# A change to a kernel

A Trainium2 kernel in Tile. Each change is traced through the code before it is run; then its result is given, and at the end why.

## The inputs

From the reference program:

~~~python
D_MODEL = 1024
BATCH = 1
SEQ = 256
DEPTH = 2
D_FF = 2816
NORM_EPS = 1e-5
CONV_W = 3
HEAD_SIZE = 64
N_HEADS = D_MODEL // HEAD_SIZE
D_DECAY_LORA = 64
D_AAA_LORA = 64
D_MV_LORA = 32
D_GATE_LORA = 160
GN_EPS = 64e-5
N_MIX = 6
N_CONV = (DEPTH + 1) // 2
N_RWKV = DEPTH // 2
N_VRES = max(N_RWKV - 1, 0)
kernel_name = "hybrid_shortconv_rwkv7_macaron"
_drawn_inputs = setup_inputs
def setup_inputs(seed: int = 0) -> dict:
    key = jax.random.key(seed)
    ks = iter(jax.random.split(key, 40))
    nrm = lambda shape, scale: jax.random.normal(next(ks), shape, jnp.float32) * scale
    uni = lambda shape, lo, hi: jax.random.uniform(next(ks), shape, jnp.float32, lo, hi)
    D, F, H, N = D_MODEL, D_FF, N_HEADS, HEAD_SIZE
    R = N_RWKV
    return {
        "x": nrm((BATCH, SEQ, D), 1.0),
        "norm_g": 1.0 + nrm((DEPTH, 3, D), 0.02),
        "final_g": 1.0 + nrm((D,), 0.02),
        "ffn_w_gu": nrm((DEPTH, 2, D, 2 * F), D ** -0.5),
        "ffn_w_d": nrm((DEPTH, 2, F, D), F ** -0.5),
        "conv_w_in": nrm((N_CONV, D, 3 * D), D ** -0.5),
        "conv_w": nrm((N_CONV, CONV_W, D), CONV_W ** -0.5),
        "conv_w_out": nrm((N_CONV, D, D), D ** -0.5),
        "rwkv_mu": uni((R, N_MIX, D), 0.0, 1.0),
        "rwkv_w_rkv": nrm((R, 3, D, D), D ** -0.5),
        "rwkv_w0": uni((R, D), -5.0, 1.0),
        "rwkv_w1": nrm((R, D, D_DECAY_LORA), D ** -0.5),
        "rwkv_w2": nrm((R, D_DECAY_LORA, D), 0.1 * D_DECAY_LORA ** -0.5),
        "rwkv_a0": nrm((R, D), 0.1),
        "rwkv_a1": nrm((R, D, D_AAA_LORA), D ** -0.5),
        "rwkv_a2": nrm((R, D_AAA_LORA, D), 0.1 * D_AAA_LORA ** -0.5),
        "rwkv_g1": nrm((R, D, D_GATE_LORA), D ** -0.5),
        "rwkv_g2": nrm((R, D_GATE_LORA, D), D_GATE_LORA ** -0.5),
        "rwkv_k_k": 0.85 + nrm((R, D), 0.02),
        "rwkv_k_a": 1.0 + nrm((R, D), 0.02),
        "rwkv_r_k": nrm((R, H, N), 0.1),
        "rwkv_ln_w": 1.0 + nrm((R, D), 0.02),
        "rwkv_ln_b": nrm((R, D), 0.02),
        "rwkv_w_o": nrm((R, D, D), D ** -0.5),
        "rwkv_v0": 1.0 + nrm((N_VRES, D), 0.1),
        "rwkv_v1": nrm((N_VRES, D, D_MV_LORA), D ** -0.5),
        "rwkv_v2": nrm((N_VRES, D_MV_LORA, D), 0.1 * D_MV_LORA ** -0.5),
    }
def setup_inputs(seed=0):
    import zlib
    import numpy as np
    out = dict(_drawn_inputs(seed))
    spreads = {}
    factors = {'final_g': 21.532,
     'rwkv_w1': 8.0,
     'rwkv_w2': 8.0,
     'rwkv_a0': 2.925,
     'rwkv_a1': 4.096,
     'rwkv_a2': 3.281,
     'rwkv_k_k': 200.0,
     'rwkv_k_a': 6.442,
     'rwkv_ln_w': 58.918,
     'rwkv_ln_b': 61.254}
    for name, (base, spread) in spreads.items():
        noise = np.random.default_rng([zlib.crc32(name.encode()), seed]).standard_normal(out[name].shape)
        drawn = base * np.exp(spread * noise) if base else spread * noise
        out[name] = __import__('jax').numpy.asarray(drawn.astype(out[name].dtype))
    for name, factor in factors.items():
        out[name] = (out[name] * factor).astype(out[name].dtype)
    return out
~~~

## The kernel

This version passes the check below. Parts that the changes do not touch are left out, as marked.

~~~python
from collections import deque
from contextlib import ExitStack, contextmanager, nullcontext
from types import SimpleNamespace
import concourse.bass as bass
import concourse.tile as tile
from concourse import mybir
from concourse._compat import with_exitstack
from concourse.masks import make_identity
F32 = mybir.dt.float32
F32R = mybir.dt.float32r
AF = mybir.ActivationFunctionType
ALU = mybir.AluOpType
AX = mybir.AxisListType
T = 256
D = 1024
F = 2816
H = 16
KT = D // 128
FT = F // 128
KAPPA = 0.6065306597126334
class Trunk:
    def __init__(self, ctx, tc, bufs):
        self.tc, self.nc = tc, tc.nc
        nc = tc.nc
        self.const = ctx.enter_context(tc.tile_pool(name="const", bufs=1))
        self.rwp = ctx.enter_context(tc.tile_pool(name="rwp", bufs=1))
        self.front = ctx.enter_context(tc.tile_pool(name="front", bufs=1))
        self.dram = ctx.enter_context(tc.tile_pool(name="dram", bufs=1, space=bass.MemoryType.DRAM))
        self.parts, self.to_part, self.to_split, self.to_store = {}, deque(), deque(), deque()
        self.trp = ctx.enter_context(tc.tile_pool(name="trp", bufs=2, space=bass.MemoryType.PSUM))
        self.turn = False
        self.raw_bufs, self.hi_bufs, self.lo_bufs = bufs
        self.fixed = self.const.tile([128, 1298], F32, name="fixed")
# ... lines 34 to 36 left out
        self.x = self.const.tile([128, 2, D], F32, name="x")
        self.nhalf = self.fixed_cols(8)
        nc.gpsimd.memset(self.nhalf, -0.5)
    def load(self, dst, src):
        return self.tc.keep_in_program_order(self.nc.sync.dma_start(dst, src))
    def mm(self, out, lhsT, rhs):
        self.tc.keep_in_program_order(self.nc.tensor.matmul(out, lhsT, rhs, start=True, stop=True))
    def tp(self, out, in_):
        self.tc.keep_in_program_order(self.nc.tensor.transpose(out=out, in_=in_, identity=self.ident))
    def fixed_cols(self, n):
        c0 = self.fixed_used
        self.fixed_used += n
        return self.fixed[:, c0:c0 + n]
    @contextmanager
    def wide_weights(self):
        with self.tc.tile_pool(name="wp", bufs=1, reuse_waits="tile") as self.wp:
            yield
    @contextmanager
    def banks(self, **bufs):
        with self.tc.tile_pool(name="ps", bufs=1, space=bass.MemoryType.PSUM, reuse_waits="tile") as ps:
            self.ps, self.bank_bufs = ps, bufs
            self.mm_tags = deque(bufs)
            yield
    def bank(self, tag, name=None):
        return self.ps.tile([128, 512], F32, tag=tag, name=name or tag, bufs=self.bank_bufs[tag])
    def mm_bank(self, name):
        self.mm_tags.rotate(-1)
        return self.bank(self.mm_tags[-1], name)
    def tr_bank(self, name):
        return self.trp.tile([128, 512], F32, tag="tr", name=name, bufs=2)
    def weights(self, src, shape, name, between=()):
        nc = self.nc
        raw = self.wp.tile(shape, F32, tag="raw", name="raw_" + name, bufs=self.raw_bufs)
        hi = self.wp.tile(shape, F32R, tag="whi", name="hi_" + name, bufs=self.hi_bufs)
        lo = self.wp.tile(shape, F32R, tag="wlo", name="lo_" + name, bufs=self.lo_bufs)
# ... lines 72 to 84 left out
    def product(self, out, xh, xl, wh, wl, start, stop, keep=lambda z: z):
        mm = self.nc.tensor.matmul
        keep(mm(out, xh, wh, start=start, stop=False))
        keep(mm(out, xh, wl, start=False, stop=False))
        keep(mm(out, xl, wh, start=False, stop=stop))
    def split(self, hi, lo, src, keep=lambda z: z):
        keep(self.nc.scalar.copy(hi, src))
        keep(self.nc.vector.tensor_tensor(lo, src, hi.bitcast(F32), ALU.subtract))
    def wide(self, shape, name, tag="xg", bufs=3):
        return self.front.tile(shape, F32, name=name, tag=tag, bufs=bufs)
    def bcast_row(self, row, name):
        g = self.wide([128, D], name, "g", 1)
        for h in range(2):
            hs = slice(h * 512, h * 512 + 512)
            self.load(g[:, hs], row[hs].partition_broadcast(128))
        return g
    def halves(self, t):
        nc, pool = self.nc, self.front
        junk = self.wide([128, D], "junk")
        ss = pool.tile([128, 3], F32, name="ss", tag="ss", bufs=2)
        used = []
        def half(h, c0=0, n=512):
            hs = slice(h * 512 + c0, h * 512 + c0 + n)
            i = len(used)
            used.append(nc.scalar.activation(junk[:, hs], self.x[:, t, hs], AF.Square, accum_out=ss[:, i:i + 1]))
        def rstd():
            ms = pool.tile([128, 2], F32, name="ms", tag="ms", bufs=2)
            if len(used) == 3:
                nc.vector.tensor_tensor(ss[:, 0:1], ss[:, 0:1], ss[:, 1:2], ALU.add)
            n = len(used) - 1
            nc.vector.tensor_scalar(ms[:, 0:1], ss[:, 0:1], 1.0 / D, 1e-5, op0=ALU.mult, op1=ALU.add)
            nc.vector.scalar_tensor_tensor(ms[:, 1:2], ss[:, n:n + 1], 1.0 / D, ms[:, 0:1], ALU.mult, ALU.add)
            rs = pool.tile([128, 1], F32, name="rs", tag="rs", bufs=4)
            self.last_rs = nc.gpsimd.tensor_tensor(rs, ms[:, 1:2], self.nhalf[:, 0:1], ALU.pow)
            return rs
        return half, rstd
    def norm_T(self, g, first=None):
        nc = self.nc
        xh = self.front.tile([128, KT, T], F32R, name="xh")
        xl = self.front.tile([128, KT, T], F32R, name="xl")
# ... lines 125 to 166 left out
    def norm_rows(self):
# ... lines 168 to 171 left out
        after = SimpleNamespace(first=None, late=deque())
        after.ready = [self.narrow(("k", 0, i), "k") for i in range(3)]
        def turn(t):
            out = []
            for h in range(2):
                out.append(self.tr_bank("hT"))
                for j in range(4):
                    nc.tensor.transpose(out=out[h][:, j * 128:(j + 1) * 128],
                                        in_=xn[t][:, h * 512 + j * 128:h * 512 + (j + 1) * 128], identity=self.ident)
            return out
# ... lines 182 to 194 left out
        after.turn = turn
        return step, after
    def project_out(self, ah, al, kt, w_out, alpha, groups, step, out, beside=True, kc=2):
        nc = self.nc
        acc = [[self.mm_bank(f"acc{t}{h}") for h in range(2)] for t in range(2)]
# ... lines 200 to 236 left out
    def ffn_weights(self, w_gu, c=0, kh=0, between=()):
        between = between or (lambda: None,) * (c == 0 and kh == 1)
        wv = w_gu.rearrange("(k p) f -> p k f", p=128)
        return self.weights(tuple(wv[:, 4 * kh:4 * kh + 4, u * F + c * 256:u * F + c * 256 + 256] for u in range(2)),
                            [128, 4, 2, 256], "gu", between)
    def conv_weights(self, w_in, c=0, kh=0):
        between = (lambda: None,) * (c == 0 and kh == 1)
        wv = w_in.rearrange("(k p) f -> p k f", p=128)[:, 4 * kh:4 * kh + 4]
        if c < 4:
            return self.weights(tuple(wv[:, :, u * D + c * 256:u * D + c * 256 + 256] for u in (1, 2)),
                                [128, 4, 2, 256], "ci", between)
        return self.weights(wv[:, :, c * 512 - 4 * 512:c * 512 - 3 * 512], [128, 4, 512], "ci")
    def inner_part(self, normed, ps, ws, t, ks, keep):
        wh, wl = (z.rearrange("p k u f -> p k (u f)") if len(z.shape) == 4 else z for z in ws)
        ts = slice(t * 128, t * 128 + 128)
        for k in ks:
            self.product(ps, normed.xh[:, k, ts], normed.xl[:, k, ts], wh[:, k % 4], wl[:, k % 4],
                         k == 0, k == KT - 1, keep)
# ... lines 255 to 267 left out
    def ffn(self, normed, w_gu, w_d, follow, beside=True, first=0):
        nc, tc = self.nc, self.tc
        with tc.tile_pool(name="ffn", bufs=1, side="right", reuse_waits="tile") as pool, \
                (nullcontext() if normed.ps else self.banks(mm=6)):
            rstd = normed.rstd
            ah = pool.tile([128, FT, T], F32R, name="ah")
            al = pool.tile([128, FT, T], F32R, name="al")
            if normed.ps:
                normed.ready.extend(self.ffn_weights(w_gu, 1, kh) for kh in range(2))
            for c in range(FT // 2):
# ... lines 278 to 282 left out
                for t in range(2):
                    s = pool.tile([128, 256], F32, name="s", tag="s", bufs=2)
# ... lines 285 to 287 left out
                    a = pool.tile([128, 256], F32, name="a", tag="a", bufs=2)
# ... lines 289 to 296 left out
    def conv(self, normed, w_in, cw, w_out, follow):
        nc, tc = self.nc, self.tc
        with tc.tile_pool(name="conv", bufs=1, reuse_waits="tile") as pool, self.banks(mm=6):
            rstd = normed.rstd
            uh = pool.tile([128, KT, T], F32R, name="uh")
            ul = pool.tile([128, KT, T], F32R, name="ul")
            cT = pool.tile([128, KT, T], F32, name="cT")
            project = lambda c: self.inner(normed, "ci", lambda c, kh: self.conv_weights(w_in, c, kh), c)
            for c in range(4):
# ... lines 306 to 308 left out
                for t in range(2):
                    s = pool.tile([128, 256], F32, name="s", tag="s", bufs=2)
                    nc.scalar.activation(s, ps[t][:, 0:256], AF.Copy, scale=rstd[t])
                    z = pool.tile([128, 256], F32, name="z", tag="z", bufs=2)
# ... lines 313 to 316 left out
                for j in range(2):
                    k = 2 * c + j
                    nc.vector.tensor_scalar(cT[:, k], pt[:, j], cw[:, 2, k:k + 1], None, op0=ALU.mult)
                    nc.vector.scalar_tensor_tensor(cT[:, k, 1:], pt[:, j, :T - 1], cw[:, 1, k:k + 1], cT[:, k, 1:],
                                                   ALU.mult, ALU.add)
                    nc.vector.scalar_tensor_tensor(cT[:, k, 2:], pt[:, j, :T - 2], cw[:, 0, k:k + 1], cT[:, k, 2:],
                                                   ALU.mult, ALU.add)
            for c in range(2):
                self.part_some(1)
                ps = project(4 + c)
                b = pool.tile([128, 2, 512], F32, name="b", tag="b", bufs=2)
                for t in range(2):
                    nc.scalar.activation(b[:, t], ps[t], AF.Copy, scale=rstd[t])
                for i in range(2):
                    pt = self.tr_bank("bT").rearrange("p (j t) -> p j t", j=2)
                    for t in range(2):
                        for j in range(2):
                            jj = 2 * i + j
                            nc.tensor.transpose(out=pt[:, j, t * 128:t * 128 + 128],
                                                in_=b[:, t, jj * 128:jj * 128 + 128], identity=self.ident)
                    ks = slice(4 * c + 2 * i, 4 * c + 2 * i + 2)
                    u = pool.tile([128, 2, T], F32, name="u", tag="u", bufs=2)
                    nc.vector.tensor_tensor(u, pt, cT[:, ks], ALU.mult)
                    self.split(uh[:, ks], ul[:, ks], u)
            step, out = follow()
            self.project_out(uh, ul, KT, w_out, 1.0, [1, 1, 2], step, out)
        return out
    def channel_vectors(self, rows, src_list):
# ... lines 345 to 347 left out
        for src in src_list:
            s = src.rearrange("m (k p) -> (m k) p", p=128)
            self.load(v[r0:r0 + s.shape[0]], s)
            r0 += s.shape[0]
        pt = self.tr_bank("cvT")
        nc.tensor.transpose(out=pt[:, :rows], in_=v, identity=self.ident[:rows, :rows])
        vT = self.fixed_cols(rows)
        nc.vector.tensor_copy(vT, pt[:, :rows])
        return vT
    def wkv_constants(self):
        nc = self.nc
        sel = nc.gpsimd.affine_select
        def tri(op):
            m = self.fixed_cols(64)
            nc.gpsimd.memset(m, 1.0)
            for e in range(2):
                r = slice(64 * e, 64 * e + 64)
                sel(out=m[r], in_=m[r], pattern=[[1, 64]], base=0, channel_multiplier=-1, compare_op=op, fill=0.0)
            return m
        self.masks = self.fixed[:, self.fixed_used:self.fixed_used + 128]
        self.strict = tri(ALU.is_gt)
        self.incl = tri(ALU.is_ge)
        self.eye = self.fixed_cols(64)
        nc.gpsimd.tensor_tensor(self.eye, self.incl, self.strict, ALU.subtract)
        self.lev = {}
        for l in (1, 2, 4, 8, 16):
            self.lev[l] = m = self.fixed_cols(64 if l == 1 else 128)
            nc.gpsimd.memset(m, 0.0)
            for e in range(2):
                r = slice(64 * e, 64 * e + 64)
                me = m[r] if l == 1 else m[r, 64 * e:64 * e + 64]
                v = me.rearrange("p (b h r) -> p b h r", h=2, r=l)[:, :, 0]
                nc.gpsimd.memset(v, 1.0)
                nb = 32 // l
                sel(out=v, in_=v, pattern=[[-2 * l, nb], [0, l]], base=-l, channel_multiplier=1,
                    compare_op=ALU.is_ge, fill=0.0)
                sel(out=v, in_=v, pattern=[[2 * l, nb], [0, l]], base=2 * l - 1, channel_multiplier=-1,
                    compare_op=ALU.is_ge, fill=0.0)
                sel(out=me, in_=me, pattern=[[-1, 64]], base=0, channel_multiplier=1,
                    compare_op=ALU.not_equal, fill=1.0)
        self.lev1T = self.fixed_cols(64)
        nc.vector.transpose(self.lev1T, self.lev[1])
        self.cum = self.fixed_cols(128)
        nc.gpsimd.memset(self.cum, 0.0)
        for e in range(2):
            r = slice(64 * e, 64 * e + 64)
            nc.gpsimd.tensor_copy(self.cum[r, r], self.incl[r])
        pt = self.tr_bank("count")
        ones = self.fixed_cols(8)
        nc.gpsimd.memset(ones, 1.0)
        nc.tensor.matmul(pt[:, 0:8], self.cum, ones, start=True, stop=True)
        self.decay = self.fixed_cols(8)
        for i, (m, a) in enumerate(((-KAPPA / 2, 0.0), (KAPPA / 2, 0.0), (-KAPPA / 2, KAPPA / 2))):
            nc.vector.tensor_scalar(self.decay[:, i:i + 1], pt[:, i:i + 1], m, a, op0=ALU.mult, op1=ALU.add)
    def wkv_static(self, pool):
        nc = self.nc
        self.xfix, self.p32 = [], []
        for i in range(2):
            xfix = pool.tile([128, 4, 64], F32, name=f"xfix{i}")
            p32 = pool.tile([128, 4, 64], F32, name=f"p32{i}")
            for z in (xfix, p32):
                nc.gpsimd.tensor_copy(z, self.eye.unsqueeze(1).broadcast_to([128, 4, 64]))
            self.xfix.append(xfix)
            self.p32.append(p32)
    @staticmethod
    def tokens(z, c, e):
        return z[64 * c:64 * c + 64].rearrange("p (q e j) -> p q e j", e=2, j=64)[:, :, e]
    def wkv_inverse(self, pool, u, par):
        nc = self.nc
        x0, p32 = self.xfix[par], self.p32[par]
        all4 = lambda m: m.unsqueeze(1).broadcast_to([128, 4, 64])
        src = None
        def ready(l):
            old = x0 if l == 1 else src[:, :, 1]
            xr = pool.tile([128, 4, 2, 64], F32, name=f"xr{par}", bufs=1) if l > 1 else None
            def rest():
                if l > 2:
                    n = 2 if l < 32 else 1
                    nc.scalar.copy(xr[:, :, 0:n], src[:, :, 0:n])
                elif l == 2:
                    nc.gpsimd.tensor_tensor(xr[:, :, 0], x0, all4(self.lev1T), ALU.mult)
                    nc.scalar.copy(xr[:, :, 1], src[:, :, 1])
            if l < 32:
                pb = pool.tile([128, 4, 64], F32, name=f"pb{par}", bufs=1)
                nc.vector.transpose(pb, old)
                rest()
                if l == 1:
                    nc.vector.tensor_tensor(pb, pb, all4(self.lev[l]), ALU.mult)
                else:
                    pd = pool.tile([128, 4, 2, 64], F32, name=f"pd{par}", bufs=1)
                    nc.vector.tensor_tensor(pd, pb.unsqueeze(2).broadcast_to([128, 4, 2, 64]),
                                            self.lev[l].rearrange("p (e m) -> p e m", e=2).unsqueeze(1).broadcast_to([128, 4, 2, 64]), ALU.mult)
                    pb = pd
            else:
                pb = p32
                for e in range(2):
                    lo, hi = slice(64 * e, 64 * e + 32), slice(64 * e + 32, 64 * e + 64)
                    nc.vector.transpose(pb[hi, :, 0:32], old[lo, :, 32:64])
                rest()
            return pb, xr
        pb, xr = ready(1)
        yield
        for l in (1, 2, 4, 8, 16, 32):
            i0, i1 = 0 if l > 1 else 1, 2 if l < 32 else 1
            src = self.bank("xr").rearrange("p (q i m) -> p q i m", q=4, i=2)
            for q in range(4):
                if 1 < l < 32:
                    self.mm(src[:, q], pb[:, q].rearrange("p e m -> p (e m)"), xr[:, q])
                    continue
                for e in range(2):
                    re = slice(64 * e, 64 * e + 64)
                    rhs = x0[re, q].unsqueeze(1) if l == 1 else xr[re, q, 0:i1]
                    self.mm(src[re, q, i0:i1], pb[re, q], rhs)
            yield
            if l < 32:
                pb, xr = ready(2 * l)
            else:
                u["tt"] = pool.tile([128, 2, 2, 64], F32, name="tt", bufs=2)
                nc.scalar.copy(u["tt"].rearrange("p c q m -> p (c q) m"), src[:, :, 0])
            yield
    def wkv_chunk(self, pool, u, c, first, nxt, y):
        nc = self.nc
        ar, bkt, br, tt, hvu, pc = u["ar"], u["bkt"], u["br"], u["tt"], u["hvu"][c], u["pc"][:, :, c]
        if first:
            for e in range(2):
                nc.gpsimd.memset(hvu[64 * e:64 * e + 64, :, e], 0.0)
        ps = self.bank("ch").rearrange("p (i q m) -> p i q m", i=4, q=2)
        both = [(p, e, slice(64 * e, 64 * e + 64), slice(64 - 64 * e, 128 - 64 * e)) for p in range(2) for e in range(2)]
        halves = both[0:2]
        for p, e, re, ro in both:
            self.mm(ps[re, 0, p], ar[:, c, p, e, 0], hvu[:, p, e])
        for p, e, re, ro in both:
            self.mm(ps[ro, 2, p], ar[:, c, p, e, 1], hvu[:, p, e])
        yield
        rc = pool.tile([128, 2, 64], F32, name="rc", bufs=1)
        nc.scalar.copy(rc, ps[:, 0])
        if nxt is not None and not first:
            hp = pool.tile([128, 2, 64], F32, name="hp", bufs=1)
            for _, e, re, ro in halves:
                nc.gpsimd.tensor_tensor(hp[re], hvu[re, :, e], pc[re].unsqueeze(2).broadcast_to([64, 2, 64]), ALU.mult)
        yield
        for p, e, re, ro in both:
            self.mm(ps[re, 1, p], tt[re, c, p], rc[re, p])
        yield
        for _, e, re, ro in halves:
            (nc.vector.tensor_copy, nc.scalar.copy)[e](hvu[re, :, e], ps[re, 1])
        for _, e, re, ro in halves:
            nc.scalar.copy(self.tokens(y, c, e), ps[ro, 2])
        yield
        if nxt is not None:
            for p, e, re, ro in both:
                self.mm(ps[re, 3, p], bkt[:, c, p, e], hvu[:, p, e])
        for p, e, re, ro in both:
            self.mm(ps[ro, 0, p], br[re, c, p], hvu[re, p, e])
        yield
        if nxt is not None:
            for _, e, re, ro in halves if first else ():
                nc.vector.tensor_tensor(nxt[re, :, e], ps[re, 3], pc[re].unsqueeze(2).broadcast_to([64, 2, 64]), ALU.mult)
            for p, e, re, ro in both:
                if not first:
                    nc.vector.scalar_tensor_tensor(nxt[re, p, e], ps[re, 3, p], pc[re, p:p + 1], hp[re, p], ALU.mult,
                                                   ALU.add)
        for _, e, re, ro in halves:
            yv = self.tokens(y, c, e)
            nc.vector.tensor_tensor(yv, ps[ro, 0], yv, ALU.add)
        yield
    def part_later(self, key, src):
        self.to_part.append((key, src))
    def part_some(self, n):
        nc = self.nc
        while self.to_store:
            key, hl = self.to_store.popleft()
            self.parts[key] = self.dram.tile([128, 2, 512], F32, name="parts_%d" % len(self.parts))
# ... lines 521 to 527 left out
        for _ in range(min(n, len(self.to_part))):
# ... lines 529 to 533 left out
    def part_tile(self, name):
        return self.rwp.tile([128, 2, 512], F32, tag="hl", name=name, bufs=8)
    def narrow(self, key, name):
        hl = self.part_tile("hl_" + name)
        self.load(hl, self.parts[key])
        return hl[:, 0].bitcast(F32R), hl[:, 1].bitcast(F32R)
# ... lines 540 to 557 left out
    def rwkv(self, normed, g, mu, wa1, prm, follow, w_gu, ctx):
        nc, tc = self.nc, self.tc
        with tc.tile_pool(name="rwkv", bufs=1, side="right", reuse_waits="tile") as cp:
            xs = {n: [cp.tile([128, KT, T], F32R, name=f"x{n}{p}") for p in "hl"] for n in "rv"}
            xs["k"] = [self.front.tile([128, KT, T], F32R, name="x" + p) for p in "hl"]
            gT = cp.tile([128, 2, T], F32, name="gT")
            g2 = self.wide([128, D], "g2a", "g", 1), cp.tile([128, 256], F32, name="g2b")
            rows = {}
            def row_tile(q, *names):
                tl = self.wide([128, len(names), 256], "rows")
                for i, n in enumerate(names):
                    self.load(tl[:, i], prm[n][q * 256:q * 256 + 256].partition_broadcast(128))
                    rows[q, n] = tl[:, i]
            def row_loads():
                row_tile(0, "k_k", "k_a", "r_k")
                row_tile(0, "ln_w", "ln_b")
                self.load(g2[0], prm["g2"][0:128])
                for j in range(4):
                    self.load(g2[1][32 * j:32 * j + 32], prm["g2"][128:160, 256 * j:256 * j + 256])
            lora = []
            for n in "wa":
                lT = cp.tile([65, T], F32, name=n + "T")
                o = cp.tile([65, D], F32, name=n + "2")
                lora.append((lT, o))
            krv = {}
            def project(q, n, bank, keep=lambda z: z):
                xh, xl = xs[n]
                at = {}
                def run(k0, ws):
# ... lines 587 to 596 left out
                    if k0 == KT - 2:
                        krv[q, n] = cp.tile([128, 2, 256], F32, name="p" + n, bufs=3 if n == "v" else 2)
# ... lines 599 to 602 left out
            with tc.tile_pool(name="rwkvA", bufs=1, reuse_waits="tile") as pool, self.banks(mm=6):
                P = [p for q in (1, 2, 3) for n in "krv" for p in project(q, n, "pj", self.tc.keep_in_program_order)]
                loaded = {}
                def ahead():
                    for i in range(4):
                        loaded[i] = [self.narrow(P[i][0][0], "n")]
# ... lines 609 to 612 left out
            def first_weights():
                for kh in range(2):
                    parts = [cp.tile([128, 4, 2, 256], F32, name=f"w{kh}{p}", tag=f"x{'rv'[kh]}{p}") for p in "hl"]
                    first.append([z.bitcast(F32R) for z in parts])
                    for k in (0, 2):
                        for u in range(2):
                            yield ("gu", 4 * kh + k, u), [z[:, k:k + 2, u] for z in parts]
            ctx.enter_context(self.banks(G=1, xr=1, ch=1, fin=1, pj=2))
            with tc.tile_pool(name="rwkvB", bufs=1, reuse_waits="tile") as pool:
# ... lines 622 to 624 left out
    def rwkv_inputs(self, pool, normed, g, mu, wa1, prm, xs, lora, gT, project, row_loads, ahead):
        nc = self.nc
        hT = pool.tile([128, KT, T + 1], F32, name="hT")
        nc.gpsimd.memset(hT[:, :, 0:1], 0.0)
        for lT, _ in lora:
# ... lines 630 to 633 left out
        xx = pool.tile([128, KT, T], F32, name="xx")
        def here(t, banks):
            for h, pt in enumerate(banks):
                for j in range(4):
                    k, out = 4 * h + j, slice(1 + t * 128, 129 + t * 128)
                    if h + t < 2:
                        nc.scalar.activation(hT[:, k, out], pt[:, j * 128:j * 128 + 128], AF.Copy, scale=g[:, k:k + 1])
                    else:
                        nc.vector.tensor_scalar(hT[:, k, out], pt[:, j * 128:j * 128 + 128], g[:, k:k + 1], None,
                                                op0=ALU.mult)
        def less(t):
            ts = slice(t * 128, t * 128 + 128)
            nc.vector.tensor_tensor(xx[:, :, ts], hT[:, :, ts], h0[:, :, ts], ALU.subtract)
        def adapt(t, ks):
            for k in ks:
                for i, w in enumerate(wa1[k // 4]):
                    t0 = t * 128 + 1 - i
                    keep(nc.tensor.matmul(wa[:, t * 128:t * 128 + 128], w[:, k % 4], hT[:, k, t0:t0 + 128],
                                          start=i + k == 0, stop=i == 1 and k == KT - 1))
        def mix(i, k0, n):
            m = pool.tile([128, n, T], F32, name="xs", bufs=3)
            for k in range(k0, k0 + n):
                nc.vector.scalar_tensor_tensor(m[:, k - k0], xx[:, k], mu[:, i, k:k + 1], h0[:, k],
                                               ALU.mult, ALU.add)
            return m
        wg = pool.tile([128, KT, 256], F32, name="l5")
        pg = [self.mm_bank("l") for _ in range(2)]
        def gate_weights():
            self.load(wg[:, :, 0:160], prm["g1"].rearrange("(k p) n -> p k n", p=128))
            for j in range(1, 4):
                nc.gpsimd.tensor_copy(wg[:, :, 128 + 32 * j:160 + 32 * j], wg[:, :, 128:160])
        def gate():
            for k0 in range(0, KT, 2):
                m = mix(5, k0, 2)
                for j in range(2):
                    for i, z in enumerate(pg):
                        keep(nc.tensor.matmul(z[:, 0:T], wg[:, k0 + j, i * 128:i * 128 + 128], m[:, j], start=k0 + j == 0,
                                              stop=k0 + j == KT - 1))
        steps = [(k0, n, *p) for n in "krv" for k0, p in zip(range(0, KT, 2), project(0, n, "mm", keep))]
        parts, ws, runs = {}, deque(), deque()
        row_loads()
        for i, n in enumerate("wa"):
            self.load(lora[i][1][0:64], prm[n + "2"])
            self.load(lora[i][1][64:65], prm[n + "0"])
        def weights(m):
            if m < len(steps):
                ws.append([self.narrow(z, steps[m][1]) for z in steps[m][2]])
        with self.tc.manual_schedule(engines={mybir.EngineType.Activation, mybir.EngineType.DVE}):
            here(0, normed.banks)
            ws.extend([z] for z in normed.ready)
# ... lines 684 to 691 left out
            for m in range(len(steps) + 2):
                if m < len(steps):
                    k0, n = steps[m][0:2]
                    hi, lo = (z[:, k0:k0 + 2] for z in xs[n])
                    parts[m] = hi, lo, mix(dict(k=1, r=0, v=2)[n], k0, 2)
                    nc.scalar.copy(parts[m][0], parts[m][2])
                    weights(m + 3)
                if m == 2:
                    nc.scalar.activation(lora[0][0][0:64], wa[0:64, 0:T], AF.Tanh)
                    nc.scalar.copy(lora[1][0][0:64], wa[64:128, 0:T])
                if m == 9:
                    gate_weights()
                if 0 <= m - 2:
                    deque(runs.popleft())
                if 0 <= m - 1 < len(steps):
                    hi, lo, z = parts.pop(m - 1)
                    nc.vector.tensor_tensor(lo, z, hi.bitcast(F32), ALU.subtract)
                    runs.append(steps[m - 1][3](ws.popleft()))
                    next(runs[-1])
            gate()
            ahead()
            for i, z in enumerate(pg):
                nc.scalar.activation(gT[:, i], z[:, 0:T], AF.Tanh, scale=0.5)
                nc.vector.tensor_scalar(gT[:, i], gT[:, i], 0.5, 0.5, op0=ALU.mult, op1=ALU.add)
    def rwkv_heads(self, pool, prm, krv, lora, gT, g2, rows, row_tile, P, loaded, follow,
                   first_weights, first):
        nc = self.nc
        tt, stt = nc.vector.tensor_tensor, nc.vector.scalar_tensor_tensor
        hd = lambda z: z.rearrange("p (h j) -> p h j", j=64)
        bc = lambda z: z.unsqueeze(2).broadcast_to([128, 4, 64])
        T2 = lambda name, b=1: pool.tile([128, 256], F32, name=name, bufs=b)
        s4 = lambda name, b=2: pool.tile([128, 4], F32, name=name, bufs=b)
        us, o = [], {}
        keep = self.tc.keep_in_program_order
        def front(n):
            q, t = divmod(n, 2)
            ts, cs = slice(t * 128, t * 128 + 128), slice(q * 256, q * 256 + 256)
            u = dict(bon=s4("bon", 4), hvu=[])
            us.append(u)
            k, r = (krv[q, i][:, t] for i in "kr")
            P, iP, PP, kk, b, am, rt = (T2(i) for i in ("P", "iP", "PP", "kk", "b", "am", "rt"))
            sa = pool.tile([128, 2, 256], F32, name="sa")
            z = self.tr_bank("z").rearrange("p (i n) -> p i n", i=2)
            for i, (lT, w2) in enumerate(lora):
                self.mm(z[:, i], lT[:, ts], w2[:, cs])
            yield
            nc.gpsimd.tensor_tensor(kk, k, rows[q, "k_k"], ALU.mult)
# ... lines 739 to 744 left out
            yield
            cp = self.tr_bank("cum")
            self.mm(cp[:, 0:256], self.cum, s)
            yield
            ss, rn = s4("ss4"), s4("rn4")
# ... lines 750 to 752 left out
            yield
            tt(PP, cp[:, 0:256], s, ALU.subtract)
            nc.scalar.activation(P, cp[:, 0:256], AF.Exp, scale=-KAPPA / 2, bias=self.decay[:, 0:1])
            nc.scalar.activation(PP, PP, AF.Exp, scale=-KAPPA / 2, bias=self.decay[:, 2:3])
            yield
            nc.gpsimd.tensor_tensor(rt, r, P, ALU.mult)
            tt(hd(kk), hd(kk), bc(rn), ALU.mult)
            yield
            stt(b, a, 1.0, kk, ALU.add, ALU.mult)
            stt(PP, kk, -1.0, PP, ALU.mult, ALU.mult)
            yield
            nc.scalar.activation(iP, cp[:, 0:256], AF.Exp, scale=KAPPA / 2, bias=self.decay[:, 1:2])
            stt(b, b, 0.5, iP, ALU.mult, ALU.mult)
            stt(iP, am, 0.5, iP, ALU.mult, ALU.mult)
            nc.gpsimd.tensor_tensor(am, r, am, ALU.mult)
            nc.gpsimd.tensor_tensor(am, am, rows[q, "r_k"], ALU.mult)
            yield
            x0 = self.xfix[n % 2]
            ar = u["ar"] = pool.tile([128, 2, 2, 2, 2, 64], F32, name="ar", bufs=3)
            bkt = u["bkt"] = pool.tile([128, 2, 2, 2, 64], F32, name="bkt", bufs=3)
            br = u["br"] = pool.tile([128, 2, 2, 64], F32, name="br", bufs=3)
            bk = pool.tile([128, 2, 2, 2, 64], F32, name="bk")
            for pair, put in (((PP, rt), lambda re, e, j: ar[re, :, :, e, j]),
                              ((b, iP), lambda re, e, j: bk[re, :, :, j ^ e])):
                pt = self.tr_bank("wT").rearrange("p (i q t) -> p i q t", i=2, q=2)
                for j, src in enumerate(pair):
                    for p in range(2):
                        self.tp(pt[:, j, p], src[:, p * 128:p * 128 + 128])
                yield
                pv = pt.rearrange("p i q (c s) -> p i c q s", c=2)
                for j in range(2):
                    for e in range(2):
                        re = slice(64 * e, 64 * e + 64)
                        nc.scalar.copy(put(re, e, j), pv[re, j])
                yield
            f = lambda z: z.rearrange("p c q t -> p (c q) t")
            by4 = lambda m, n=64: m.unsqueeze(1).broadcast_to([64, 4, n])
            for e in range(2):
                re, ro = slice(64 * e, 64 * e + 64), slice(64 - 64 * e, 128 - 64 * e)
                g = (self.tr_bank("G1") if e else self.bank("G")).rearrange("p (c q s t) -> p c q s t", c=2, q=2, s=2)
                for c in range(2):
                    for p in range(2):
                        self.mm(g[:, c, p], bk[re, c, p], ar[re, c, p, e])
                yield
                nc.vector.copy_predicated(x0[re], by4(self.strict[re]).bitcast(mybir.dt.uint32), f(g[re, :, :, 0]))
                if e == 1:
                    u["inv"] = inverse(n)
                    next(u["inv"])
                    yield
                nc.vector.tensor_tensor(ar[ro, :, :, e].rearrange("p c q s t -> p (c q) (s t)"),
                                        g[ro].rearrange("p c q s t -> p (c q) (s t)"), by4(self.masks[ro], 128), ALU.mult)
                nc.vector.tensor_tensor(f(br[re]), f(g[re, :, :, 1]), by4(self.incl[re]), ALU.mult)
                for c in range(2):
                    nc.scalar.copy(bkt[re, c, :, e], self.tokens(b, c, e))
                    nc.scalar.copy(bkt[ro, c, :, e], self.tokens(iP, c, e))
                yield
            cp = self.bank("G", "PT")[:, 0:256]
            for p in range(2):
                self.tp(cp[:, p * 128:p * 128 + 128], P[:, p * 128:p * 128 + 128])
            u["pc"] = s4("pc", 3).rearrange("p (q c) -> p q c", q=2)
            nc.scalar.copy(u["pc"], cp.rearrange("p (q c s) -> p q c s", q=2, c=2)[:, :, :, 63])
            nc.vector.tensor_reduce(u["bon"], hd(am), AX.X, ALU.add)
            nc.vector.tensor_scalar(u["bon"], u["bon"], 0.5, None, op0=ALU.mult)
            yield
        def inverse(n):
            q, t = divmod(n, 2)
            for i, _ in enumerate(self.wkv_inverse(pool, us[n], n % 2)):
                if i in (6, 8):
                    c = i // 2 - 3
                    h = pool.tile([128, 2, 2, 64], F32, name="hvu", bufs=6)
                    for e in range(2):
                        nc.scalar.copy(h[64 - 64 * e:128 - 64 * e, :, e], self.tokens(krv[q, "v"][:, t], c, e))
                    us[n]["hvu"].append(h)
                yield
        def chain(n):
            u = us[n]
            u["y"] = T2("y", 2)
            for c in range(2):
                nxt = u["hvu"][1] if c == 0 else us[n + 1]["hvu"][0] if n % 2 == 0 else None
                yield from self.wkv_chunk(pool, u, c, n % 2 == 0 and c == 0, nxt, u["y"])
        def finish(n):
            q, t = divmod(n, 2)
            ts, cs = slice(t * 128, t * 128 + 128), slice(q * 256, q * 256 + 256)
            u, v, y = us[n], krv[q, "v"][:, t], us[n]["y"]
            s1, s2, rn = s4("s1"), s4("s2"), s4("rn4b")
            bv = T2("bv")
            nc.vector.tensor_reduce(s1, hd(y), AX.X, ALU.add)
            nc.vector.tensor_scalar(s1, s1, 1.0 / 64, None, op0=ALU.mult)
            tt(hd(y), hd(y), bc(s1), ALU.subtract)
            yield
            nc.scalar.activation(bv, y, AF.Square)
            yield
            nc.vector.tensor_reduce(s2, hd(bv), AX.X, ALU.add)
            nc.vector.tensor_scalar(s2, s2, 1.0 / 64, 64e-5, op0=ALU.mult, op1=ALU.add)
            nc.gpsimd.tensor_tensor(rn, s2, self.nhalf[:, 0:4], ALU.pow)
            nc.gpsimd.tensor_tensor(hd(bv), hd(v), bc(u["bon"]), ALU.mult)
            nc.gpsimd.tensor_tensor(bv, bv, rows[q, "ln_b"], ALU.add)
            yield
            gp = self.bank("fin", "g")[:, 0:256]
            qs = slice(32 * q, 32 * q + 32)
            keep(nc.tensor.matmul(gp, gT[:, 0, ts], g2[0][:, cs], start=True, stop=False))
            keep(nc.tensor.matmul(gp, gT[qs, 1, ts], g2[1][qs], start=False, stop=True))
            yield
            tt(hd(y), hd(y), bc(rn), ALU.mult)
            tt(y, y, rows[q, "ln_w"], ALU.mult)
            yield
            tt(y, y, bv, ALU.add)
            tt(y, y, gp, ALU.mult)
            yield
            if t == 0:
                o[q] = [pool.tile([128, 2, T], F32R, name="o" + p, bufs=3) for p in "hl"]
            pt = self.bank("fin", "oT").rearrange("p (k t) -> p k t", k=4)[:, 0:2]
            for j in range(2):
                self.tp(pt[:, j], y[:, j * 128:(j + 1) * 128])
            yield
            self.split(o[q][0][:, :, ts], o[q][1][:, :, ts], pt)
            yield
        def out_steps(q, order, banks=("pj",), step=None):
            ws = {}
            def run(t, h, new):
                if new:
                    ws[h] = new
                ts, hs = slice(t * 128, t * 128 + 128), slice(h * 512, h * 512 + 512)
                ps = self.bank(banks[h % len(banks)])
                oh, ol = o[q]
                for j, (wh, wl) in enumerate(ws[h]):
                    if j == 1:
                        yield
                    self.product(ps, oh[:, j, ts], ol[:, j, ts], wh, wl, j == 0, j == 1, keep)
                tt(self.x[:, t, hs], self.x[:, t, hs], ps, ALU.add)
                if step:
                    posts.append(step(t, h))
# ... lines 885 to 888 left out
        O = [out_steps(q, by_h) for q in range(3)]
        counts = [21, 10, 7, 10, 8, 10, 4, 12, 6, 8]
        step, after = follow()
        posts = deque()
        tail = out_steps(3, by_t, step=step)
        todo = deque(P + O[0] + O[1] + O[2] + tail)
        sources = deque((i, z, None) for i, (src, _) in enumerate(todo) for z in src if i >= len(loaded))
        done = [0, len(loaded)]
        def feed():
            if done[0] >= len(P):
                for j, z in enumerate(first_weights):
                    sources.insert(2 * j, (None, *z))
            while sources and (done[1] < 8 or sources[0][2]):
                i, key, to = sources.popleft()
                if to:
                    for j in range(2):
                        self.load(to[j], self.parts[key][:, j].rearrange("p (k n) -> p k n", k=2))
                else:
                    loaded.setdefault(i, []).append(self.narrow(key, "n"))
                    done[1] += 1
        def filler():
            if now:
                src, run = now.pop()
                next(run)
                done[0] += 1
                done[1] -= (2, 1, 0)[len(src)]
            else:
                src, run = todo.popleft()
                run = run(loaded.pop(done[0], []))
                next(run)
                now.append((src, run))
# ... lines 920 to 932 left out
        for _ in range(scores[0][5].count("F")):
# ... lines 934 to 954 left out
        after.ps = [self.bank(tag, f"gu{t}") for t, tag in enumerate(("G", "xr"))]
        def inner(t, k):
            self.inner_part(after, after.ps[t], first[k // 2], t, range(2 * k, 2 * k + 2), keep)
# ... lines 958 to 980 left out
    def before(emit, then):
        emit()
        return then()
    fw = lambda i, j: lambda: k.ffn_weights(ffn_w_gu[i, j])
    def load_x(t, h):
        hs = slice(h * 512, h * 512 + 512)
        k.load(k.x[:, t, hs], x[0, t * 128:t * 128 + 128, hs])
# ... lines 988 to 1023 left out
_INS = ['x', 'norm_g', 'final_g', 'ffn_w_gu', 'ffn_w_d', 'conv_w_in', 'conv_w', 'conv_w_out', 'rwkv_mu', 'rwkv_w_rkv',
        'rwkv_w0', 'rwkv_w1', 'rwkv_w2', 'rwkv_a0', 'rwkv_a1', 'rwkv_a2', 'rwkv_g1', 'rwkv_g2', 'rwkv_k_k', 'rwkv_k_a',
        'rwkv_r_k', 'rwkv_ln_w', 'rwkv_ln_b', 'rwkv_w_o']
def kernel(**inputs):
# ... lines 1028 to 1032 left out
    for name in _INS:
        a = np.ascontiguousarray(inputs[name])
        arrays[f"in_{name}_dram"] = a
        args.append(nc.dram_tensor(f"in_{name}_dram", a.shape, mybir.dt.from_np(a.dtype), kind="ExternalInput").ap())
    args.append(nc.dram_tensor("out_0_dram", (1, T, D), F32, kind="ExternalOutput").ap())
# ... lines 1038 to 1042 left out
~~~

## The check

Each version is built for the chip and then run in the instruction-level simulator with its race detector on. The run must end, and the outputs must be finite and agree with the reference within bounds. A version can fail by a data race, a semaphore race, a deadlock, NaN or inf, wrong values, a read of memory that it has not written, or a refusal by the build. The simulator fills memory that was never written with NaN and refuses most reads of bytes that still belong to an earlier tile. Tile gives a tile its slot at its first write; tiles of one tag take their slots in the order in which the code first writes them, while other ready work may be reordered; a deadlock over slots is found when the kernel is built.

## Change 1, to the kernel above

~~~diff
--- before.py
+++ after.py
@@ -371,11 +371,11 @@
         nc.gpsimd.tensor_tensor(self.eye, self.incl, self.strict, ALU.subtract)
         self.lev = {}
         for l in (1, 2, 4, 8, 16):
-            self.lev[l] = m = self.fixed_cols(64 if l == 1 else 128)
+            self.lev[l] = m = self.fixed_cols(64)
             nc.gpsimd.memset(m, 0.0)
             for e in range(2):
                 r = slice(64 * e, 64 * e + 64)
-                me = m[r] if l == 1 else m[r, 64 * e:64 * e + 64]
+                me = m[r]
                 v = me.rearrange("p (b h r) -> p b h r", h=2, r=l)[:, :, 0]
                 nc.gpsimd.memset(v, 1.0)
                 nb = 32 // l
@@ -431,13 +431,7 @@
                 pb = pool.tile([128, 4, 64], F32, name=f"pb{par}", bufs=1)
                 nc.vector.transpose(pb, old)
                 rest()
-                if l == 1:
-                    nc.vector.tensor_tensor(pb, pb, all4(self.lev[l]), ALU.mult)
-                else:
-                    pd = pool.tile([128, 4, 2, 64], F32, name=f"pd{par}", bufs=1)
-                    nc.vector.tensor_tensor(pd, pb.unsqueeze(2).broadcast_to([128, 4, 2, 64]),
-                                            self.lev[l].rearrange("p (e m) -> p e m", e=2).unsqueeze(1).broadcast_to([128, 4, 2, 64]), ALU.mult)
-                    pb = pd
+                nc.vector.tensor_tensor(pb, pb, all4(self.lev[l]), ALU.mult)
             else:
                 pb = p32
                 for e in range(2):
@@ -451,13 +445,11 @@
             i0, i1 = 0 if l > 1 else 1, 2 if l < 32 else 1
             src = self.bank("xr").rearrange("p (q i m) -> p q i m", q=4, i=2)
             for q in range(4):
-                if 1 < l < 32:
-                    self.mm(src[:, q], pb[:, q].rearrange("p e m -> p (e m)"), xr[:, q])
-                    continue
                 for e in range(2):
-                    re = slice(64 * e, 64 * e + 64)
+                    to = e ^ (q % 2 if 1 < l < 32 else 0)
+                    re, out = slice(64 * e, 64 * e + 64), slice(64 * to, 64 * to + 64)
                     rhs = x0[re, q].unsqueeze(1) if l == 1 else xr[re, q, 0:i1]
-                    self.mm(src[re, q, i0:i1], pb[re, q], rhs)
+                    self.mm(src[out, q, i0:i1], pb[re, q], rhs)
             yield
             if l < 32:
                 pb, xr = ready(2 * l)
@@ -772,8 +764,7 @@
             bkt = u["bkt"] = pool.tile([128, 2, 2, 2, 64], F32, name="bkt", bufs=3)
             br = u["br"] = pool.tile([128, 2, 2, 64], F32, name="br", bufs=3)
             bk = pool.tile([128, 2, 2, 2, 64], F32, name="bk")
-            for pair, put in (((PP, rt), lambda re, e, j: ar[re, :, :, e, j]),
-                              ((b, iP), lambda re, e, j: bk[re, :, :, j ^ e])):
+            for pair, own in (((PP, rt), True), ((b, iP), False)):
                 pt = self.tr_bank("wT").rearrange("p (i q t) -> p i q t", i=2, q=2)
                 for j, src in enumerate(pair):
                     for p in range(2):
@@ -781,27 +772,34 @@
                 yield
                 pv = pt.rearrange("p i q (c s) -> p i c q s", c=2)
                 for j in range(2):
-                    for e in range(2):
-                        re = slice(64 * e, 64 * e + 64)
-                        nc.scalar.copy(put(re, e, j), pv[re, j])
+                    if own:
+                        for e in range(2):
+                            re = slice(64 * e, 64 * e + 64)
+                            nc.scalar.copy(ar[re, :, :, e, j], pv[re, j])
+                    else:
+                        nc.scalar.copy(bk[:, :, :, j], pv[:, j])
                 yield
             f = lambda z: z.rearrange("p c q t -> p (c q) t")
-            by4 = lambda m, n=64: m.unsqueeze(1).broadcast_to([64, 4, n])
-            for e in range(2):
-                re, ro = slice(64 * e, 64 * e + 64), slice(64 - 64 * e, 128 - 64 * e)
-                g = (self.tr_bank("G1") if e else self.bank("G")).rearrange("p (c q s t) -> p c q s t", c=2, q=2, s=2)
-                for c in range(2):
-                    for p in range(2):
-                        self.mm(g[:, c, p], bk[re, c, p], ar[re, c, p, e])
-                yield
-                nc.vector.copy_predicated(x0[re], by4(self.strict[re]).bitcast(mybir.dt.uint32), f(g[re, :, :, 0]))
-                if e == 1:
-                    u["inv"] = inverse(n)
-                    next(u["inv"])
-                    yield
+            by4 = lambda m, n=64: m.unsqueeze(1).broadcast_to([m.shape[0], 4, n])
+            gb, gk = (z.rearrange("p (c q s t) -> p c q s t", c=2, q=2, s=2)
+                      for z in (self.bank("G"), self.tr_bank("G1")))
+            own = [(e, slice(64 * e, 64 * e + 64), slice(64 - 64 * e, 128 - 64 * e)) for e in range(2)]
+            for c in range(2):
+                for p in range(2):
+                    for e, re, ro in own:
+                        self.mm(gb[re, c, p], bk[re, c, p, 0], ar[re, c, p, e])
+                    for e, re, ro in own:
+                        self.mm(gk[ro, c, p], bk[re, c, p, 1], ar[re, c, p, e])
+            yield
+            nc.vector.copy_predicated(x0, by4(self.strict).bitcast(mybir.dt.uint32), f(gb[:, :, :, 0]))
+            u["inv"] = inverse(n)
+            next(u["inv"])
+            yield
+            nc.vector.tensor_tensor(f(br), f(gb[:, :, :, 1]), by4(self.incl), ALU.mult)
+            yield
+            for e, re, ro in own:
                 nc.vector.tensor_tensor(ar[ro, :, :, e].rearrange("p c q s t -> p (c q) (s t)"),
-                                        g[ro].rearrange("p c q s t -> p (c q) (s t)"), by4(self.masks[ro], 128), ALU.mult)
-                nc.vector.tensor_tensor(f(br[re]), f(g[re, :, :, 1]), by4(self.incl[re]), ALU.mult)
+                                        gk[ro].rearrange("p c q s t -> p (c q) (s t)"), by4(self.masks[ro], 128), ALU.mult)
                 for c in range(2):
                     nc.scalar.copy(bkt[re, c, :, e], self.tokens(b, c, e))
                     nc.scalar.copy(bkt[ro, c, :, e], self.tokens(iP, c, e))
~~~

### Trace

1. The diff, hunk by hunk.
- Hunk 1, `wkv_constants`: `lev[l]` for l = 2..16 shrinks from 128 to 64 columns of `fixed`, and `me = m[r]` for every l.
- Hunk 2, `ready`: tile `pd` goes; `pb` [128,4,64] is masked in place by `all4(self.lev[l])`.
- Hunk 3, `wkv_inverse`: the one 128-row matmul per q becomes two 64-row matmuls into bank tag `xr`, with output half `to = e ^ (q % 2 ...)`.
- Hunks 4 and 5, `front`: `bk` is filled by one 128-partition copy per j, without the `j ^ e` swap.
- Hunk 5, `front`: `gb` (tag `G`) and `gk` (tag `tr`) are both written by both halves e; the readers of x0, `br` and `ar[ro]` change; one yield moves.

2. Constants. `fixed_used` ends 4 × 64 = 256 columns lower, inside 1298. `memset(m, 0.0)` covers all 64 columns on 128 partitions, so `all4(self.lev[l])` reads written bytes. Both halves hold the same 64×64 pattern, which is what the two diagonal blocks held before. `self.masks` is taken ahead of `lev` and keeps its offset.

3. `ready(l)`, l < 32. `pb` is written whole by `nc.vector.transpose(pb, old)` and then multiplied in place on VectorE; both SBUF inputs start at partition 0. The waits that leave with `pd` are its slot reuse only; `pb` with `bufs=1` now waits for the matmuls that read it, and those were issued in the previous trip, so no cycle forms.

4. Does the `to` swap put data in the wrong half? For odd q:
- l = 1: to = e, no swap.
- l = 2, 4, 8, 16: to = e ^ 1, four swaps.
- l = 32: to = e.

Between trips `pb` and `xr` are both built from the same `src`, and `lev[l]` is equal on both halves, so each product `pb[re, q]`, `xr[re, q]` pairs data of one head. At l = 2, `xr[:, :, 0]` comes from x0 (unswapped) and `src[:, :, 1]` from l = 1 (unswapped). After four swaps the halves are back in place for `ready(32)` and `u["tt"]`. The values stay with their heads.

5. Is all of `src` written before it is read? For 1 < l < 32, i0:i1 = 0:2; e = 0, 1 give `to` in {0, 1} for each q, so all 128 partitions × 512 columns are written. Each matmul has `start=True, stop=True`, so no accumulation depends on written-bits.

6. `bk`, `gb`, `gk` values. The old `g[:, c, p]` had lhsT `bk[re, c, p]` with slot `j ^ e`: b landed on output partitions re, iP on ro. The new `gb[re, c, p]` uses `bk[re, c, p, 0]` (b) and `gk[ro, c, p]` uses `bk[re, c, p, 1]` (iP), the same products. `bk[:, :, :, j]` is written on all partitions for j = 0, 1 before those reads. The moving operand `ar[re, c, p, e]` is written in the `own` copies; the writes to `ar[ro, :, :, e]` come after all matmuls and touch the other half.

7. Generator steps. Old yields in the block: e = 0 gives 2, e = 1 gives 3, total 5. New: after the matmuls, after `next(u["inv"])`, after `br`, and two in the `own` loop, total 5. `u["inv"]` is created at the second step in place of the fourth, so it exists earlier than before. The interleaving that drives these generators is left out, as is the order in which `gk` holds a `tr` slot (bufs=2) against other `tr_bank` calls; no deadlock follows from the printed lines.

8. PSUM banks: which PE tiles write one bank next to each other? The row tile follows the start partition of lhsT and rhs, the column tile follows the output's start partition. The Trainium skill, PSUM — Partial Sum Buffer, states that different row tiles may not access the same bank at the same time without software synchronisation, and that the error was measured when they write one bank × quadrant. `self.mm` adds only `keep_in_program_order`, which is queue order; Tile gives two neighbouring TensorE instructions that write one tile no more than that.

9. `gb` and `gk` under that rule. For c = 0, p = 0:
- `gb[0:64]` from row tile 0, `gb[64:128]` from row tile 64.
- `gk[64:128]` from row tile 0, `gk[0:64]` from row tile 64.

The same map holds for every (c, p). In each bank a quadrant is written by one row tile only: `gb` quadrants 0-1 by row 0, 2-3 by row 64; `gk` the reverse. The two tiles are both live, so they sit in different banks. Per bank × quadrant there is no pair from different row tiles here.

10. `src` under that rule. `xr=1` gives one bank, [128, q=4, i=2, m=64] = 512 fp32 columns. At l = 1 and l = 32, to = e, so quadrants 0-1 see row tile 0 only and quadrants 2-3 row tile 64 only. At l = 2, in issue order:
- q = 0, e = 0: row tile 0 → partitions 0:64, columns 0:128.
- q = 0, e = 1: row tile 64 → partitions 64:128, columns 0:128.
- q = 1, e = 0: row tile 0 → partitions 64:128, columns 128:256.
- q = 1, e = 1: row tile 64 → partitions 0:64, columns 128:256.
- q = 2, e = 0: row tile 0 → partitions 0:64, columns 256:384.

The second and third matmuls are neighbours on TensorE, come from row tiles 64 and 0, and write quadrants 2-3 of the same bank. The fourth and fifth do the same on quadrants 0-1, and q = 2, e = 1 with q = 3, e = 0 on quadrants 2-3 again.

11. Is there a wait between those neighbours? Their outputs are disjoint columns and both only read `pb` and `xr`; both are TensorE instructions that write one tile, to which Tile gives queue order only (step 8), so no semaphore stands between them; no `yield` or other instruction lies inside the q loop. The Trainium skill, TensorE: Matmul & The Clock Gate, states that matmuls on different row groups run concurrently, starting a few ns apart, though they start and end in order. In-order start and end does not keep their writes apart. Each writes 128 fp32 columns, above the 4 columns at which the collision error was measured. The removed matmul `self.mm(src[:, q], ...)` used all 128 rows, one row tile, and had no such pair. The pattern repeats at l = 4, 8, 16 in every `inverse(n)`.

12. Other places. `copy_predicated(x0, ...)` and the `br` product each take one PSUM input on VectorE, both from `gb`; `gk` is read by VectorE alone. The `bk` copies read `pt` on ScalarE only. Space shrinks by `pd`.

13. Weighing. Values, shapes and first writes trace through unchanged (steps 2 to 7), so wrong values, NaN and unwritten reads are not expected. The fault found is step 10: adjacent, unsynchronised TensorE writes from row tiles 64 and 0 into one bank × quadrant of `src`, present on every schedule and first met at l = 2 of `inverse(0)`, between q = 0, e = 1 and q = 1, e = 0. A slot deadlock on tag `tr` rests on unprinted lines and ranks below it. The version is forecast to fail with a PSUM bank conflict, a data race.

Verdict before the run: it fails with a data race (chance of passing: 10 in 100).

### Result

The version failed with a data race.

~~~text
PsumBankConflict: PSUM bank conflict (core 0): PE WRITE(xr_5997) and the earlier PE WRITE(xr_5997) both use PSUM bank 5, partitions 64-95, and nothing orders them: the earlier instruction is PE instruction #3373 and engine PE is only synchronized with PE instructions through #3364. PSUM collision: two Tensor Engine matmuls from different row tiles (stationary operands at SBUF partitions 64 and 0, tiling mode 64x64) write the same PSUM bank quadrant (partitions 64-127 and 64-127) without ordering. The PE array runs different row tiles of one tiling mode concurrently; on trn2 this is NRT error 1004 (PSUM_COLLISION) at 4 or more fp32 columns per matmul and silently wrong sums at 1-2 columns.
Prior Instruction I-5999 :  PE Matmult out=[dt.float32@xr_5997_set+32768:[[512, 64], [1, 128]]] in=[dt.float32@xr0_5982_set+32768:[[512, 64], [1, 128]], dt.float32@pb0_5983_set+16384:[[256, 64], [1, 64]]] start_tensor_calc=True stop_tensor_calc=True tile_size=(64, 64) tile_position=(64, 64) 
Current Instruction I-6000 :  PE Matmult out=[dt.float32@xr_5997_set+32896:[[512, 64], [1, 128]]] in=[dt.float32@xr0_5982_set+128:[[512, 64], [1, 128]], dt.float32@pb0_5983_set+64:[[256, 64], [1, 64]]] start_tensor_calc=True stop_tensor_calc=True tile_size=(64, 64) tile_position=(0, 64) 
~~~

## Trying a fix

Step 10 found it: I-5999 (row tile 64, q = 0) and I-6000 (row tile 0, q = 1) write partitions 64-127 of `xr_5997`, bank 5. The added `to` swap sets this off. The repair must give each quadrant of `src` one row tile, so `out` becomes `re`.

~~~diff
--- before.py
+++ after.py
@@ -447,8 +447,7 @@
             for q in range(4):
                 for e in range(2):
-                    to = e ^ (q % 2 if 1 < l < 32 else 0)
-                    re, out = slice(64 * e, 64 * e + 64), slice(64 * to, 64 * to + 64)
+                    re = slice(64 * e, 64 * e + 64)
                     rhs = x0[re, q].unsqueeze(1) if l == 1 else xr[re, q, 0:i1]
-                    self.mm(src[out, q, i0:i1], pb[re, q], rhs)
+                    self.mm(src[re, q, i0:i1], pb[re, q], rhs)
             yield
             if l < 32:
~~~

Every level now sends row tile 0 to partitions 0-63 of `src` and row tile 64 to partitions 64-127, as l = 1 and l = 32 already did. The 64-row products, smaller masks and separate `gb` and `gk` stay. Each head keeps its half, so the values hold, and no space or wait is added. The remaining risk is a later fault that the stopped run hid, in the interleaving by the left-out driver; it weighs little, since the build had succeeded. Chance of passing: 90 in 100.

The patched version passed the check.

The run confirms that the pair is gone and that no later fault was hidden behind it; the patched version was not run on a chip. The patch cures the fault: each bank × quadrant of `src` keeps one row tile at every level, with no wait added. It gives up the `to` swap for odd q, a part of the change, and keeps the 64-row products. One row tile per quadrant of `src` is one repair, not the only one as "must" in the try has it: separate banks or a wait between the two row tiles would also meet the rule.

## Why change 1 failed

The deciding rule is in the message and in the Trainium skill, PSUM — Partial Sum Buffer: different row tiles of one tiling mode must not write one bank × quadrant without ordering, even at disjoint columns. Queue order does not supply that ordering. Before the change, one 128-row matmul per q at these levels left no second row tile.

The fault is real on a chip: at 128 fp32 columns per matmul the message gives error 1004 (not run).

The trace in hindsight. The forecast was right. Steps 10 and 11 decided it, and both hold. The message does not print l; 128 columns fit any of l = 2..16, and l = 2 is the first issued. Step 7 left the driver of the generators and the `tr` slot order to unprinted lines; the version was built, so no slot deadlock existed. The patched version keeps the `gb` and `gk` writes of step 9, and its pass agrees with that step. It drops the `to` swap, so its run did not test the values that step 4 traces through the swap.

To carry over. When a 128-row matmul is split into 64-row matmuls, tabulate for each PSUM bank and quadrant which row tile (start partition of the operands) writes it. Two row tiles of one tiling mode on one bank × quadrant need separate quadrants, separate banks, or a wait or an explicit drain, even at disjoint columns.
